# A change to a kernel

A Trainium2 kernel in raw Bass. Each change is traced through the code before it is run; then its result is given, and at the end why.

## The inputs

From the reference program:

~~~python
D_MODEL = 1024
BATCH = 1
SEQ = 512
DEPTH = 1
N_MEM = 256
XATTN_HEADS = 4
XATTN_HEAD_DIM = D_MODEL // XATTN_HEADS
D_FF = 2816
GLA_HEADS = 4
GLA_DK = 64
GLA_DV = 128
GLA_KEY_W = GLA_HEADS * GLA_DK
GLA_VAL_W = GLA_HEADS * GLA_DV
GATE_RANK = 16
GATE_TAU = 16.0
CHUNK = 64
CONV_W = 512
CONV_K = 3
D_MIX = GLA_VAL_W + CONV_W
EPS = 1e-6
IN_SPLITS = (GLA_KEY_W, GLA_KEY_W, GLA_VAL_W, GLA_VAL_W, GATE_RANK, GATE_RANK,
             CONV_W, CONV_W, CONV_W)
D_IN = sum(IN_SPLITS)
DEPTH_2 = 2
N_MIXERS = 2
N_META = 16
N_HEADS = 16
QK_NOPE_DIM = 64
QK_ROPE_DIM = 32
QK_HEAD_DIM = QK_NOPE_DIM + QK_ROPE_DIM
V_HEAD_DIM = 64
Q_LORA_RANK = 384
KV_LORA_RANK = 256
ROPE_THETA = 10000.0
Q_BLOCK = 128
POOL_WINDOWS = (2, 4, 8, 16)
N_POOL_GROUPS = len(POOL_WINDOWS)
POOL_GROUP_DIM = D_MODEL // N_POOL_GROUPS
CONV_WIDTH = 3
NORM_EPS = 1e-6
N_MLA_LAYERS = len(range(0, DEPTH_2, N_MIXERS))
N_POOL_LAYERS = DEPTH_2 - N_MLA_LAYERS
_drawn_inputs = setup_inputs
def setup_inputs(seed=0):
    out = dict(first_inputs(seed))
    for name, value in second_inputs(seed + 1).items():
        if name != "x":
            out[name + "_2"] = value
    return out
def setup_inputs(seed=0):
    import zlib
    import numpy as np
    out = dict(_drawn_inputs(seed))
    spreads = {}
    factors = {'ffn1_norm': 3.031,
     'gla_norm': 5.481,
     'conv_b': 3.444,
     'xattn_norm': 8.0,
     'mem_norm': 7.861,
     'ffn2_norm': 5.431,
     'ffn_conv_b_2': 5.291}
    for name, (base, spread) in spreads.items():
        noise = np.random.default_rng([zlib.crc32(name.encode()), seed]).standard_normal(out[name].shape)
        drawn = base * np.exp(spread * noise) if base else spread * noise
        out[name] = __import__('jax').numpy.asarray(drawn.astype(out[name].dtype))
    for name, factor in factors.items():
        out[name] = (out[name] * factor).astype(out[name].dtype)
    return out
~~~

## The kernel

This version passes the check below. Parts that the changes do not touch are left out, as marked.

~~~python
from contextlib import ExitStack
import numpy as np
import concourse.bass as bass
from concourse import mybir
F32 = mybir.dt.float32
F32R = mybir.dt.float32r
U32 = mybir.dt.uint32
ALU = mybir.AluOpType
ACT = mybir.ActivationFunctionType
AX = mybir.AxisListType
P = 128
D = 1024
KD = D // P
S1 = 512
META = 16
# ... lines 16 to 21 left out
FT = F // P
# ... lines 23 to 26 left out
GH, GDK, GDV, CHUNK = 4, 64, 128, 64
NCH = S1 // CHUNK
MH, NOPE, ROPE, VD = 16, 64, 32, 64
# ... lines 30 to 32 left out
RAW, SPLIT = 4, 2
SLOT = 8 * P
# ... lines 35 to 56 left out
    same = (p // CHUNK) == (f // CHUNK)
# ... lines 58 to 85 left out
    def inc(self, ins, key):
        self.done += 1
        assert self.order[key] == self.done, (key, self.done)
        ins.then_inc(self.sem, 1)
    def wait(self, eng, key):
        eng.wait_ge(self.sem, self.order[key])
class Unit:
    def __init__(self, kt, cols, src, form=None):
        self.kt, self.cols, self.src, self.form = kt, cols, src, form
# ... lines 95 to 103 left out
def program(nc, ctx, A, out):
# ... lines 105 to 112 left out
    w_hi = sb("w_hi", [P, SPLIT, SLOT], F32R)
    w_lo = sb("w_lo", [P, SPLIT, SLOT], F32R)
# ... lines 115 to 156 left out
    kst_tok = sb("kst_tok", [P, 4, 4, P], scope=mix)
    v_tok = sb("v_tok", [P, 4, GH * GDV], scope=mix)
# ... lines 159 to 163 left out
    dec = sb("dec", [P, 4, NCH], scope=mix)
# ... lines 165 to 174 left out
    state = sb("state", [P, 4, NCH, GDV], scope=mix_c)
    att = sb("att", [P, 2, 2, S1], scope=mix_c)
# ... lines 177 to 229 left out
    lo_done = sem("lo_done")
    unit_summed = sem("unit_summed")
    unit_read = sem("unit_read")
    x_hi = sem("x_hi")
    x_lo = sem("x_lo")
# ... lines 235 to 266 left out
    act_mix = Signal(sem("act_mix"))
    dve_mix = Signal(sem("dve_mix"))
# ... lines 269 to 295 left out
    def straight(view, kt, width=P, form=None):
        return Unit(kt, width, lambda i, v=view: v, form)
# ... lines 298 to 341 left out
    FLAT = []
# ... lines 343 to 374 left out
    def sp_unit(sp, n, it, u):
        if n >= RAW or not (isinstance(it, int) and it == 0):
            sp.wait_ge(lo_done, halves(n, it, 1 - RAW, 0))
        sp.dma_start(raw_view(n, u), u.src(it)).then_inc(raw_loaded[n % RAW], 16)
    def walk(eng, step):
        n = 0
        for s in SEGS:
            if isinstance(s, Loop):
                for j, u in enumerate(s.units):
                    step(eng, n + j, 0, u)
                if s.count > 1:
                    with eng.Fori(1, s.count) as it:
                        for j, u in enumerate(s.units):
                            step(eng, n + j, it, u)
                n += 4 * s.count
            else:
                step(eng, n, 0, s)
                n += 1
            yield n
    def pool_unit(pool, n, it, u):
        pieces = hi_lo_pieces(n, u, w_lo)
        for i, (d, r, h) in enumerate(pieces):
# ... lines 397 to 399 left out
            if u.form is None:
                ins.then_inc(lo_done, 1)
        if u.form is not None:
            ins.then_inc(lo_done, 2)
    def act_hi(act, n, it, u):
        act.wait_ge(raw_loaded[n % RAW], 16 * (n // RAW + 1) if isinstance(it, int) and it == 0
                    else 16 * it + 16 * (n // RAW + 1))
        if n >= SPLIT or not (isinstance(it, int) and it == 0):
            act.wait_ge(unit_summed, later(n, it, 1 - SPLIT))
        for d, r, _ in hi_lo_pieces(n, u, w_hi):
# ... lines 410 to 415 left out
    def hi_to(act, n):
        while hi_next[0] <= min(n, NUNITS - 1):
            act_hi(act, hi_next[0], 0, FLAT[hi_next[0]])
# ... lines 419 to 434 left out
    def pe_unit(pe, n, it, u, ahi, alo, outs, ready=None, cols0=0, signal=True, wait=True, ks=None):
# ... lines 436 to 438 left out
        s = n % SPLIT
        there = 0
        for k in ks or range(u.kt):
            need = 1 if k < u.kt // 2 else 2
            if need > there:
                pe.wait_ge(lo_done, halves(n, it, 0, need))
                there = need
            if ready:
                ready(k)
            c0 = k * u.cols + cols0
            wh, wl = w_hi[:, s, c0:c0 + P], w_lo[:, s, c0:c0 + P]
            for ps, c, w in outs:
                nc.tensor.matmul(ps, wh, ahi(k)[:, c:c + w], start=(k == 0), stop=False)
            for ps, c, w in outs:
                nc.tensor.matmul(ps, wh, alo(k)[:, c:c + w], start=False, stop=False)
            for ps, c, w in outs:
                ins = nc.tensor.matmul(ps, wl, ahi(k)[:, c:c + w], start=False, stop=(k == u.kt - 1))
        if signal:
            ins.then_inc(unit_summed, 1)
    def outs_of(pair, blk):
        return [(PS[pair][:, c, 0:w], c0, w) for c, c0, w in chunks(blk)]
    def pe_norm(pe, s, pair, blk):
        pe.wait_ge(acc_done, KD * s + KD)
        for ps, c, w in outs_of(pair, blk):
            ins = nc.tensor.matmul(ps, ones, acc[:, c:c + w], start=True, stop=True)
        return ins
    def pe_square(pe, s, pair, blk, k):
        pe.wait_ge(sq_done, KD * s + k + 1)
        for ps, c, w in outs_of(pair, blk):
            ins = nc.tensor.matmul(ps, ones, sq[:, k % 2, c:c + w], start=(k == 0), stop=(k == KD - 1))
        ins.then_inc(acc_done, 1)
    def pe_first_unit(pe, n, s, d, blk, free):
# ... lines 471 to 473 left out
        def ready(k):
            if k:
                pe_square(pe, s, pair, blk, k - 1)
            pe.wait_ge(x_lo, KD * d + k + 1)
        pe_unit(pe, n, 0, FLAT[n], lambda k: hi(k, blk), lambda k: lo(k, blk), outs_of(n % 4, blk), ready)
# ... lines 479 to 481 left out
        def link(ins):
            n[0] += 1
            ins.then_inc(sm, 1)
            eng.wait_ge(sm, n[0])
# ... lines 486 to 489 left out
    D_FFN1, D_MIX, D_MIXO, D_XAT, D_XATO, D_FFN2, D_MLA, D_CF0, D_POOL, D_CF1 = range(10)
# ... lines 491 to 493 left out
    act_end.declare(*[("diag", m) for m in range(KD)], ("x_out", 0), "root")
# ... lines 495 to 513 left out
        nc.scalar.activation(hi(m, blk), xt(m, blk), ACT.Identity, scale=gain(m)).then_inc(x_hi, 1)
# ... lines 515 to 518 left out
    def dve_split(dve, d, m, blk, gain):
        dve.wait_ge(x_hi, m + (KD * d + 1))
        nc.vector.scalar_tensor_tensor(lo(m, blk), xt(m, blk), gain(m), hi(m, blk).bitcast(F32), ALU.mult,
                                       ALU.subtract).then_inc(x_lo, 1)
    def dve_acc(dve, s, m, j, w):
# ... lines 524 to 526 left out
        else:
            dve.wait_ge(acc_done, m + KD * s)
            nc.vector.tensor_tensor(acc[:, 0:w], acc[:, 0:w], sq[:, j % 2, 0:w], ALU.add).then_inc(acc_done, 1)
# ... lines 530 to 542 left out
    def newton(link, r, v, t, s, last=None):
        link(nc.vector.tensor_tensor(t, s, s, ALU.mult))
        link(nc.vector.scalar_tensor_tensor(t, t, -0.5, v, ALU.mult, ALU.mult))
        (last or link)(nc.vector.scalar_tensor_tensor(r, t, 1.5, s, ALU.add, ALU.mult))
    def dve_norm(dve, link, s, pair, blk, rc=0):
# ... lines 548 to 552 left out
        if rc:
            link(nc.vector.tensor_scalar(ms[:, w:w + rc], PS[pair][:, 1, 0:rc], 1.0 / D, EPS, ALU.mult, ALU.add))
        nc.vector.tensor_scalar(sv(ms[:, 0:w], blk), psv(pair, blk), 1.0 / D, EPS, ALU.mult, ALU.add).then_inc(norm_ms, 1)
# ... lines 556 to 567 left out
    def row_loads():
        loads = []
        for g, group in enumerate(GROUP_ROWS):
# ... lines 571 to 580 left out
    def act_start(act):
# ... lines 582 to 584 left out
        for to, v in ROW_LOADS[1:ACT_ROWS]:
            act.dma_start(to, v).then_inc(rows_in, 16)
# ... lines 587 to 609 left out
    def pe_rows(pe):
        pe.wait_ge(rest_in, 16)
        pe.wait_ge(rows_in, 16 * (len(ROW_LOADS) - 1))
        for g, n in enumerate(GROUP_SIZES):
            ins = nc.tensor.transpose(PS[g // 4][:, 1, (g % 4) * P:(g % 4) * P + n], rows[0:n, g, :], ident[0:n, 0:n])
        turned.inc(ins, "cols")
    def dve_rows(dve, link):
        turned.wait(dve, "cols")
        for g, n in enumerate(GROUP_SIZES):
# ... lines 619 to 625 left out
        link(nc.vector.tensor_reduce(meta_sq[:, :], meta_t[:, :, :].rearrange("p k t -> p t k"), AX.X, ALU.add))
# ... lines 627 to 641 left out
    def pe_ffn(pe, name, blk, inv, s, d):
        n = PHASE[name]
        for pi, (f0, nt) in enumerate(PARTS):
            def up(it, n=n, pi=pi):
                for j in range(4):
# ... lines 647 to 650 left out
                    ready = None
                    if begin and j == 0:
                        ready = lambda k: pe.wait_ge(x_lo, KD * d + k + 1)
                    if begin and j == 3:
                        pe.wait_ge(norm_ms, s + 1)
                    pe_unit(pe, n + j, it, FLAT[n + j], lambda k: hi(k, blk), lambda k: lo(k, blk),
                            outs_of((n + j) % 4, blk), ready)
# ... lines 658 to 665 left out
            def down(it, n=n, f0=f0, nt=nt):
# ... lines 667 to 669 left out
                for j, k0, k1 in steps:
                    ready = None
                    if first(it) and j == 0:
                        ready = lambda k: pe.wait_ge(hid_lo, inv * FT + f0 + k + 1)
                    pe_unit(pe, n + j, it, FLAT[n + j], lambda k: h_hi[:, k, 0:width(blk)],
                            lambda k: h_lo[:, k, 0:width(blk)], outs_of((n + j) % 4, blk), ready,
# ... lines 676 to 678 left out
    def act_ffn(act, name, blk, inv, s, after):
# ... lines 680 to 682 left out
        for pi, (f0, nt) in enumerate(PARTS):
            count = nt // 2
            def look(it, n, j, count):
                if static(it):
                    if n + j + 2 + 4 * it < NUNITS:
                        act_hi(act, n + j + 2, it, FLAT[n + j + 2 + 4 * it])
                else:
                    act_hi(act, n + j + 2, it, FLAT[n + (j + 2) % 4])
# ... lines 691 to 733 left out
    def dve_ffn(dve, link, name, blk, inv, s, after):
# ... lines 735 to 743 left out
        for pi, (f0, nt) in enumerate(PARTS):
            def up(it, n=n, f0=f0):
                for a in range(2):
                    g = (inv * FT + f0 + a) + 2 * it
                    f = (f0 + a) + 2 * it
                    for b, (buf, cv_) in enumerate(((g_buf, g_conv), (u_buf, u_conv))):
                        m = n + 2 * a + b
                        dst = buf[:, 2:2 + w] if blk > 1 else buf[:, 0:w]
                        dve.wait_ge(unit_summed, later(m, it, 1))
                        nc.vector.tensor_tensor(sv(dst, blk), psv(m % 4, blk), r, ALU.mult).then_inc(unit_read, 1)
                        if blk > 1:
# ... lines 755 to 757 left out
                            nc.vector.scalar_tensor_tensor(cv_[:, 0:w], buf[:, 1:1 + w], tap(inv - 2, 1, ft), cv_[:, 0:w],
                                                           ALU.mult, ALU.add).then_inc(conv_mid, 1)
                            dve.wait_ge(conv_mid, ci)
                            nc.vector.scalar_tensor_tensor(cv_[:, 0:w], buf[:, 0:w], tap(inv - 2, 0, ft), cv_[:, 0:w],
                                                           ALU.mult, ALU.add).then_inc(conv_done, 1)
# ... lines 763 to 776 left out
            def down(it, n=n, pi=pi, n_down=n_down):
                for j in range(4):
                    m = j + 4 * it
                    dve.wait_ge(unit_summed, later(n, it, j + 1))
                    ps = psv((n + j) % 4, blk)
                    if pi:
                        dve.wait_ge(unit_read, later(n_down, it, j + 1))
                    if blk == 1:
                        nc.vector.scalar_tensor_tensor(xt(m, 1), ps, 0.5, xt(m, 1), ALU.mult, ALU.add).then_inc(unit_read, 1)
                    elif pi == 0:
                        nc.vector.tensor_copy(sv(M[:, m, 0:w], blk), ps).then_inc(unit_read, 1)
                    else:
                        nc.vector.tensor_tensor(sv(M[:, m, 0:w], blk), ps, sv(M[:, m, 0:w], blk), ALU.add).then_inc(unit_read, 1)
# ... lines 790 to 797 left out
    def dve_post(dve, link, i, s, n, gain, d_next=None, g_next=None, blk_next=2):
        dve_norm(dve, link, s, n % 4, 2)
        for k in range(KD + 3):
# ... lines 801 to 805 left out
            if 1 <= k <= KD:
                dve.wait_ge(post_scaled, KD * i + k)
                nc.vector.tensor_tensor(X[:, k - 1, :], X[:, k - 1, :], post_t[:, (k - 1) % 3, 0:S2],
                                        ALU.add).then_inc(post_added, 1)
# ... lines 810 to 853 left out
    def act_out(act):
# ... lines 855 to 857 left out
        act_end.inc(act_rsqrt(act, sd[:, 0:S1 // P], ms[:, 0:S1 // P]), "root")
    def dve_out(dve, link):
        nt = S1 // P
        for t in (1, 2, 3):
            turned.wait(dve, ("x_out", t))
            dve_end.inc(nc.vector.tensor_copy(by_half(out_tok[:, t, :]), PS[pair_of(t)][:, :, :]), ("x_out", t))
            if t == 1:
                turned.wait(dve, "sums")
                dve_end.inc(nc.vector.tensor_scalar(ms[:, 0:nt], PS[0][:, 0, 0:nt], 1.0 / D, EPS, ALU.mult, ALU.add), "ms")
        act_end.wait(dve, "root")
        newton(link, rn[:, 0:nt], ms[:, 0:nt], rt[:, 0:nt], sd[:, 0:nt])
        dve_end.wait(dve, ("x_out", 3))
        for t in OUT_ORDER:
            turned.wait(dve, ("m_out", t))
            nc.vector.scalar_tensor_tensor(by_half(out_tok[:, t, :]), PS[pair_of(t)][:, :, :], rn[:, t:t + 1],
# ... lines 873 to 894 stand in the diff
        def unit(j, ready=None):
            pe_unit(pe, n + j, 0, FLAT[n + j], H, L, outs_of((n + j) % 4, 1), ready)
        unit(0, lambda k: pe.wait_ge(x_lo, KD * D_MIX + k + 1))
        pr_ = (n + 3) % 4
        pe.wait_ge(unit_read, n)
        pe_norm(pe, S_MIX, pr_, 1)
        for t in range(4):
            ins = nc.tensor.matmul(PS[pr_][:, 1, t:t + 1], acc[:, t * P:(t + 1) * P], ones[:, 0:1], start=True, stop=True)
        ins.then_inc(norm_sum, 1)
        unit(1)
        unit(2)
# ... lines 906 to 908 left out
        for i in range(4):
            ins = nc.tensor.matmul(SIDE[i], gate_w[:, i * P:(i + 1) * P], zz[:, :], start=True, stop=True)
        pe_mix.inc(ins, "lg")
        unit(3)
        unit(4)
        act_mix.wait(pe, "abs")
        dve_mix.wait(pe, ("min", 3))
        for i in range(4):
            m = n + 5 + i
            s = m % SPLIT
            for kk in range(2):
                pe.wait_ge(lo_done, 2 * m + kk + 1)
                k = 2 * i + kk
                wh, wl = w_hi[:, s, kk * 512:(kk + 1) * 512], w_lo[:, s, kk * 512:(kk + 1) * 512]
                for t in range(4):
                    xh, xl = H(k)[:, t * P:(t + 1) * P], L(k)[:, t * P:(t + 1) * P]
                    nc.tensor.matmul(SIDE[t], xh, wh, start=(k == 0), stop=False)
                    nc.tensor.matmul(SIDE[t], xh, wl, start=False, stop=False)
                    ins = nc.tensor.matmul(SIDE[t], xl, wh, start=False, stop=(k == KD - 1))
            ins.then_inc(unit_summed, 1)
        for j in range(4):
            unit(9 + j)
        pe.wait_ge(unit_read, n + 9)
        dve_mix.wait(pe, ("kst", 1))
        for i in range(4):
            for t in range(4):
                ins = nc.tensor.transpose(SIDE[i][:, t * P:(t + 1) * P], t3[:, i, t * P:(t + 1) * P], ident)
            pe_mix.inc(ins, ("kt", i))
        for j in range(4):
            for jj in range(2 if j < 4 else 0):
# ... lines 939 to 956 stand in the diff
                i = 2 * d + h // 2
                for t in range(4):
                    ins = nc.tensor.matmul(SIDE[2 * (h % 2) + d][:, t * P:(t + 1) * P], k_in[p0:p0 + GDK, i, t * P:(t + 1) * P],
                                           q_in[p0:p0 + GDK, i, t * P:(t + 1) * P], start=True, stop=True)
            pe_mix.inc(ins, ("att", h))
        def output(h):
            p0 = GDK * (h % 2)
            pe.wait_ge(unit_read, n + 22 + h)
            dve_mix.wait(pe, ("att", h))
            bank = PS[(n + 21 + h) % 4][:, 0, :]
            for t in range(4):
                o = bank[:, t * P:(t + 1) * P]
                v = v_tok[:, t, h * GDV:(h + 1) * GDV]
                nc.tensor.matmul(o, v, att[:, h % 2, 0, t * P:(t + 1) * P], start=True, stop=False)
                pieces = [(0, 2 * t), (0, 2 * t + 1), (1, 2 * t), (1, 2 * t + 1)]
                pieces = [(d, c) for d, c in pieces if not (d == 0 and c == 0) and not (d == 1 and c == NCH - 1)]
                for d, c in pieces:
                    i = 2 * d + h // 2
                    nc.tensor.matmul(bank[:, c * CHUNK:(c + 1) * CHUNK], state[p0:p0 + GDK, i, c, :],
                                     q_in[p0:p0 + GDK, i, c * CHUNK:(c + 1) * CHUNK], start=False, stop=False)
                ins = nc.tensor.matmul(o, v, att[:, h % 2, 1, t * P:(t + 1) * P], start=False, stop=True)
            pe_mix.inc(ins, ("o", h))
        def output_norm(h):
# ... lines 980 to 1019 stand in the diff
    def act_mixer(act):
        n = PHASE["mix"]
        hi_to(act, n + 2)
        dve_mix.wait(act, "gz")
        act.dma_start(gate_w[0:16, 0:256], A["gate_fwd_w"][0]).then_inc(small_in, 16)
        act.dma_start(gate_w[16:32, 256:512], A["gate_bwd_w"][0]).then_inc(small_in, 16)
        act_sqrt(act, S_MIX, S1 + 4)
        hi_to(act, n + 4)
        pe_mix.wait(act, "lg")
        link = lambda ins: act_link(act, ins)
        gb = [column("gate_fwd_b" if i < 2 else "gate_bwd_b", 0, i % 2) for i in range(4)]
        for i in range(3):
            dve_mix.wait(act, ("min", i))
            link(nc.scalar.activation(t1[:, i, :], SIDE[i], ACT.Abs, bias=gb[i]))
        dve_mix.wait(act, ("min", 3))
        act_mix.inc(nc.scalar.activation(t1[:, 3, :], SIDE[3], ACT.Abs, bias=gb[3]), "abs")
# ... lines 1036 to 1044 left out
        link(nc.scalar.activation(dec[:, :, :], tot[:, :, :], ACT.Exp, scale=1.0 / 16))
# ... lines 1046 to 1054 left out
        for i in range(4):
            pe_mix.wait(act, ("kt", i))
            act_mix.inc(nc.scalar.activation(kst_tok[:, i, :, :], SIDE[i].rearrange("p (t f) -> p t f", t=4), ACT.Copy),
# ... lines 1058 to 1063 left out
                                             scale=column("conv_w", (0, 1), j), bias=column("conv_b", 0, j)), ("tap", j))
        hi_to(act, n + 23)
        def square(h):
            pe_mix.wait(act, ("o", h))
            act_mix.inc(nc.scalar.activation(osq[h], PS[(n + 21 + h) % 4][:, 0, :], ACT.Square), ("osq", h))
        def root(h):
            dve_mix.wait(act, ("oms", h))
            act_mix.inc(act_rsqrt(act, OSD[h], OMS[h]), ("osd", h))
        def split(h):
            dve_mix.wait(act, ("y", h))
# ... lines 1074 to 1095 stand in the diff
        act_out_units(act, n + W_OUT, S_XAT)
    def act_out_units(act, n, s):
        for m in range(KD):
            hi_to(act, n + m + 2)
            act.wait_ge(unit_read, n + m + 1)
            act_square(act, s, m, m, xt(m, 1), S1)
    def dve_out_units(dve, n, s):
        for m in range(KD):
            dve.wait_ge(unit_summed, n + m + 1)
            nc.vector.tensor_tensor(xt(m, 1), PS[(n + m) % 4][:, 0, :], xt(m, 1), ALU.add).then_inc(unit_read, 1)
            dve_acc(dve, s, m, m, S1)
    def act_split_all(act, d, gain, n):
        act.wait_ge(unit_summed, n)
# ... lines 1109 to 1113 left out
    def dve_mixer(dve, link):
        n = PHASE["mix"]
        R = rn[:, 0:S1]
        def summed(j):
            dve.wait_ge(unit_summed, n + j + 1)
# ... lines 1119 to 1121 left out
        dve.wait_ge(unit_summed, n)
# ... lines 1123 to 1125 left out
        for t in range(2):
            nc.vector.scalar_tensor_tensor(qs[:, t, :], summed(1 + t), float(GDK ** -0.5), R, ALU.mult,
                                           ALU.mult).then_inc(unit_read, 1)
        pe_mix.wait(dve, "lg")
        for i in range(4):
            dve_mix.inc(nc.vector.tensor_scalar(t2[:, i, :], SIDE[i], column("gate_fwd_b" if i < 2 else "gate_bwd_b", 0, i % 2),
                                                0.0, ALU.add, ALU.min), ("min", i))
# ... lines 1133 to 1138 left out
        for i in range(4):
            rev = slice(None) if i < 2 else slice(None, None, -1)
            ins = nc.vector.tensor_tensor_scan(t1[:, i, :][:, rev], reset, t2[:, i, :][:, rev], 0.0, ALU.mult, ALU.add)
# ... lines 1142 to 1145 left out
        link(nc.vector.tensor_copy(tot[:, 0:2, :], t1[:, 0:2, CHUNK - 1::CHUNK]))
        link(nc.vector.tensor_copy(tot[:, 2:4, :], t1[:, 2:4, 0::CHUNK]))
        dve_mix.inc(nc.vector.tensor_tensor(t2[:, :, :].rearrange("p i (c t) -> p (i c) t", t=CHUNK),
                                            tot[:, :, :].rearrange("p i c -> p (i c)").to_broadcast([P, 4 * NCH, CHUNK]),
                                            t1[:, :, :].rearrange("p i (c t) -> p (i c) t", t=CHUNK), ALU.subtract), "diff")
# ... lines 1151 to 1164 left out
        dve.wait_ge(unit_summed, n + 9)
        for t in range(4):
            nc.vector.tensor_scalar(v_tok[:, t, :], SIDE[t], rn[:, S1 + t:S1 + t + 1], None, ALU.mult).then_inc(unit_read, 1)
        for j in range(4):
            if j >= 2:
                act_mix.wait(dve, ("r", j - 2))
            nc.vector.tensor_tensor(mtmp[:, j % 2, :], summed(9 + j), R, ALU.mult).then_inc(unit_read, 1)
        def states(i):
            pe_mix.wait(dve, ("ds", i))
# ... lines 1174 to 1192 stand in the diff
                states(0)
        states(1)
        act_mix.wait(dve, ("r", 3))
        for j in range(4):
            if j >= 2:
                dve_mix.wait(dve, ("u", j - 2))
            nc.vector.tensor_tensor(mtmp[:, j % 2, :], summed(17 + j), R, ALU.mult).then_inc(unit_read, 1)
            dve.wait_ge(unit_read, n + 18 + j)
            dve_mix.inc(nc.vector.tensor_tensor(cu[:, j, 1:S1 + 1], mtmp[:, j % 2, :], cv[:, j, :], ALU.mult), ("u", j))
# ... lines 1202 to 1217 stand in the diff
        dve_mix.inc(nc.vector.memset(att[:, :, :, :], 0.0), "attz")
        dve_mix.wait(dve, "attz")
        def masked(h):
            pe_mix.wait(dve, ("att", h))
            if h >= 2:
                pe_mix.wait(dve, ("o", h - 2))
            for d in range(2):
                mask = const[:, (C_MF, C_MB)[d]:(C_MF, C_MB)[d] + P].bitcast(U32)
                for t in range(4):
                    ins = nc.vector.copy_predicated(att[:, h % 2, d, t * P:(t + 1) * P], mask,
                                                    SIDE[2 * (h % 2) + d][:, t * P:(t + 1) * P])
                    if not (d == 1 and t == 3):
                        link(ins)
            dve_mix.inc(ins, ("att", h))
        def lower(h):
            src = o_gla[:, h % 2, :] if h < 4 else cv[:, h - 4, :]
            dve.wait_ge(x_hi, KD * D_MIXO + MIXO_ORDER.index(h) + 1)
            nc.vector.tensor_tensor(lo(h, 1), src, hi(h, 1).bitcast(F32), ALU.subtract).then_inc(x_lo, 1)
        def mean(h):
            pe_mix.wait(dve, ("osum", h))
            dve_mix.inc(nc.vector.tensor_scalar(OMS[h], SIDE[h], 1.0 / GDV, EPS, ALU.mult, ALU.add), ("oms", h))
        def normed(h):
            act_mix.wait(dve, ("osd", h))
            newton(link, OSD[h], OMS[h], rt[:, 0:S1], OSD[h])
            if h >= 2:
                dve.wait_ge(x_lo, KD * D_MIXO + MIXO_ORDER.index(h - 2) + 1)
            dve_mix.inc(nc.vector.scalar_tensor_tensor(o_gla[:, h % 2, :], PS[(n + 21 + h) % 4][:, 0, :],
# ... lines 1245 to 1271 stand in the diff
                 *[x for i in range(16) for x in (([("s", i + 2)] if i < 14 else []) + [("t", i)]
                                                  + ([("pv", i // 4 - 1)] if i % 4 == 0 and i else []))], ("pv", 3))
    act_x.declare(*[(a, k) for k in range(KD) for a in ("mhi", "msq")], "msd", ("p", 0), ("p", 1),
                  *[x for i in range(16) for x in ((("tc", i),) if i >= 14 else (("tc", i), ("p", i + 2)))])
    dve_x.declare(*[(a, k) for k in range(KD) for a in ("mlo", "macc")], "mms", "mrn", ("max", 0),
                  *[x for i in range(16) for x in ((("pn", i),) if i == 15 else (("max", i + 1), ("pn", i)))])
    XS = [PS[0][:, 0, 0:MEM], PS[0][:, 1, 0:MEM], PS[1][:, 0, 0:MEM]]
    XT = PS[1][:, 1, 0:MEM]
    def pe_xat(pe):
        n = PHASE["xat"]
        H, L = (lambda k: hi(k, 1)), (lambda k: lo(k, 1))
        MHI, MLO = (lambda k: m_hi[:, k, :]), (lambda k: m_lo[:, k, :])
        pe.wait_ge(x_loaded, 16 * (S1 // P + 1))
        for k in range(KD):
# ... lines 1286 to 1288 left out
            for t in range(2):
                ins = nc.tensor.transpose(SIDE[k % 4][:, t * P:(t + 1) * P], mem_in[:, t, k * P:(k + 1) * P], ident)
            pe_x.inc(ins, ("mt", k))
        for j in range(KD):
            pe_unit(pe, n + j, 0, FLAT[n + j], MHI, MLO, [(PS[(n + j) % 4][:, 0, 0:MEM], 0, MEM)],
                    (lambda k: dve_x.wait(pe, ("mlo", k))) if j == 0 else None)
            if j == 0:
                dve_x.wait(pe, ("macc", KD - 1))
                nc.tensor.matmul(SIDE[3][:, 0:MEM], ones, m_acc[:, :], start=True, stop=True)
                for t in range(2):
                    ins = nc.tensor.matmul(SIDE[3][:, MEM + t:MEM + t + 1], m_acc[:, t * P:(t + 1) * P], ones[:, 0:1],
# ... lines 1300 to 1302 left out
        for j in range(KD):
            m = n + KD + j
            s, hf = m % SPLIT, j // 4
            for kk in range(2):
                pe.wait_ge(lo_done, 2 * m + kk + 1)
                k = 2 * (j % 4) + kk
                wh, wl = w_hi[:, s, kk * 512:(kk + 1) * 512], w_lo[:, s, kk * 512:(kk + 1) * 512]
                for t in range(2):
                    xh, xl = m_hi[:, k, t * P:(t + 1) * P], m_lo[:, k, t * P:(t + 1) * P]
                    nc.tensor.matmul(SIDE[2 * hf + t], xh, wh, start=(k == 0), stop=False)
                    nc.tensor.matmul(SIDE[2 * hf + t], xh, wl, start=False, stop=False)
                    ins = nc.tensor.matmul(SIDE[2 * hf + t], xl, wh, start=False, stop=(k == KD - 1))
            ins.then_inc(unit_summed, 1)
# ... lines 1316 to 1319 left out
        for j in range(KD):
            if j == 3:
                pe.wait_ge(norm_ms, S_XAT + 1)
            pe_unit(pe, n + j, 0, FLAT[n + j], H, L, outs_of((n + j) % 4, 1),
                    (lambda k: pe.wait_ge(x_lo, KD * D_XAT + k + 1)) if j == 0 else None)
# ... lines 1325 to 1341 left out
        def values(h):
            act_x.wait(pe, ("tc", 4 * h + 3))
            if h >= 2:
                pe.wait_ge(x_lo, KD * D_XATO + 2 * (h - 2) + 2)
# ... lines 1346 to 1359 left out
        pe.wait_ge(x_lo, KD * (D_XATO + 1))
        for j in range(KD):
            pe_unit(pe, n + j, 0, FLAT[n + j], H, L, outs_of((n + j) % 4, 1))
    def act_xat(act):
        n = PHASE["xat"]
        for k in range(KD):
            pe_x.wait(act, ("mt", k))
            act_x.inc(nc.scalar.activation(m_hi[:, k, :], SIDE[k % 4][:, 0:MEM], ACT.Identity, scale=G_MEM(k)), ("mhi", k))
            if k >= 2:
                dve_x.wait(act, ("macc", k - 2))
            act_x.inc(nc.scalar.activation(m_sq[:, k % 2, :], SIDE[k % 4][:, 0:MEM], ACT.Square), ("msq", k))
# ... lines 1371 to 1411 left out
    def dve_xat(dve, link):
        n = PHASE["xat"]
        for k in range(KD):
            act_x.wait(dve, ("msq", k))
            dve_x.inc(nc.vector.scalar_tensor_tensor(m_lo[:, k, :], SIDE[k % 4][:, 0:MEM], G_MEM(k), m_hi[:, k, :].bitcast(F32),
# ... lines 1417 to 1419 left out
            else:
                dve_x.wait(dve, ("macc", k - 1))
                dve_x.inc(nc.vector.tensor_tensor(m_acc[:, :], m_acc[:, :], m_sq[:, k % 2, :], ALU.add), ("macc", k))
        pe_x.wait(dve, "msum")
        dve_x.inc(nc.vector.tensor_scalar(m_ms[:, :], SIDE[3][:, 0:MEM + 2], 1.0 / D, EPS, ALU.mult, ALU.add), "mms")
# ... lines 1425 to 1428 left out
        for j in range(KD):
            dve.wait_ge(unit_summed, n + j + 1)
            nc.vector.tensor_tensor(xk[:, j, :], PS[(n + j) % 4][:, 0, 0:MEM], m_rn[:, 0:MEM], ALU.mult).then_inc(unit_read, 1)
        for hf in range(2):
            dve.wait_ge(unit_summed, n + KD + 4 * hf + 4)
            for t in range(2):
                for c in range(2):
                    nc.vector.tensor_scalar(xv[:, t, hf * 512 + c * 256:hf * 512 + (c + 1) * 256],
                                            SIDE[2 * hf + t][:, c * 256:(c + 1) * 256], m_rn[:, MEM + t:MEM + t + 1], None,
# ... lines 1438 to 1440 left out
        for j in range(KD):
            dve.wait_ge(unit_summed, n + j + 1)
# ... lines 1443 to 1452 left out
        def lower(h):
            for dt in range(2):
                dve.wait_ge(x_hi, KD * D_XATO + 2 * h + dt + 1)
                nc.vector.tensor_tensor(lo(2 * h + dt, 1), PS[2 + h % 2][:, dt, :], hi(2 * h + dt, 1).bitcast(F32),
                                        ALU.subtract).then_inc(x_lo, 1)
        maximum(0)
        for i in range(16):
# ... lines 1460 to 1462 left out
            if i % 4 == 2 and i > 4:
                lower(i // 4 - 1)
        lower(3)
        dve_out_units(dve, n, S_FFN2)
        dve_split_all(dve, D_FFN2, G_FFN2)
    def fin_gain(m):
        return fin_g[:, m:m + 1] if static(m) else fin_g[:, bass.ds(m, 1)]
# ... lines 1470 to 1475 left out
    def dve_fin_split(dve, m, j):
# ... lines 1477 to 1481 left out
        nc.vector.scalar_tensor_tensor(XLO[:, m, META:S2], xt(m, 1), fin_gain(m), XHI[:, m, META:S2].bitcast(F32), ALU.mult,
                                       ALU.subtract).then_inc(x_lo, 1)
# ... lines 1484 to 1493 left out
    def dve_fin(dve, link):
        dve.wait_ge(norm_sum, len([x for x in range(S_FIN + 1) if x not in PE_SUMMED]))
        fin_sum = PS[(PHASE["mla"] + 2) % 4][:, 0, :]
        nc.vector.tensor_scalar(fin_ms, fin_sum, 1.0 / D, EPS, ALU.mult, ALU.add).then_inc(norm_ms, 1)
# ... lines 1498 to 1501 left out
        for k in range(KD):
            dve.wait_ge(sq_done, KD * S_MLA + k + 1)
            to = acc[:, META:S2]
            if k == 0:
                nc.vector.tensor_copy(to, sq[:, 0, 0:S1]).then_inc(acc_done, 1)
            else:
                dve.wait_ge(acc_done, KD * S_MLA + k)
                nc.vector.tensor_tensor(to, to, sq[:, k % 2, 0:S1], ALU.add).then_inc(acc_done, 1)
        dve.wait_ge(norm_sum, len([x for x in range(S_MLA + 1) if x not in PE_SUMMED]))
        nc.vector.scalar_tensor_tensor(two(ms[:, 0:S2]), psv((PHASE["mla"] + 3) % 4, 2), 1.0 / D, two(ms[:, 0:S2]), ALU.mult,
                                       ALU.add).then_inc(norm_ms, 1)
# ... lines 1513 to 1537 left out
    class Job:
        def __init__(self, unit, kind, at, last):
            self.unit, self.kind, self.at, self.last = unit, kind, at, last
    def kv_jobs(t):
        at = [("k", (a, c)) for a in range(2) for c in range(2)] + [("v", (0, 1)), ("v", (2, 3)), ("v", (4,))]
        return [Job(3 * t + 1, kind, (t,) + x if kind == "k" else (t, x), i == len(at) - 1) for i, (kind, x) in enumerate(at)]
# ... lines 1544 to 1561 left out
        at = JOBS.index(job)
        return JOB_BANKS[at % len(JOB_BANKS)] if at < len(FIRST_JOBS) else JOB_BANKS[0]
    def job_wait(eng, job, n, signal, unit_signal):
        if job.last:
            eng.wait_ge(unit_signal, n + job.unit + 1)
# ... lines 1567 to 1637 left out
    def pe_mla(pe):
        n = PHASE["mla"]
        for j in range(6):
# ... lines 1641 to 1646 left out
            pe_unit(pe, n + j, 0, FLAT[n + j], lambda k: hi(k, 2), lambda k: lo(k, 2), outs_of((n + j) % 4, 2),
                    (lambda k: pe.wait_ge(x_lo, KD * D_MLA + k + 1)) if j == 0 else None)
# ... lines 1649 to 1656 left out
        for pair, src in ((0, acc), (1, r_kv)):
            for ps, c, w in outs_of(pair, 2):
                nc.tensor.matmul(ps, ones, src[:, c:c + w], start=True, stop=True)
# ... lines 1660 to 1664 left out
        for ps, c, w in outs_of(3, 2):
            ins = nc.tensor.matmul(ps, const[NOPE:, C_DUP:C_DUP + P], q4[NOPE:, 1, c:c + w], start=True, stop=True)
        pe_m.inc(ins, "dup")
        dve_m.wait(pe, "kvms")
        for i, job in enumerate(FIRST_JOBS):
# ... lines 1670 to 1701 left out
    def pe_mla_out(pe, n, j, ks):
# ... lines 1703 to 1707 left out
        pe_unit(pe, n + j, 0, FLAT[n + j], lambda k: hi(k, 2), lambda k: lo(k, 2), outs_of(out_pair(j), 2),
                signal=ks[-1] == KD - 1, wait=ks[0] == 0, ks=ks)
    def pe_job(pe, n, job):
        at = JOBS.index(job)
        before = at - (len(JOB_BANKS) if at < len(FIRST_JOBS) else 1)
        if before >= 0:
            job_wait(pe, JOBS[before], n, job_read, unit_read)
        m = n + job.unit
        pe.wait_ge(lo_done, 2 * (m + 1))
        s, bank = m % SPLIT, job_bank(job)
        if job.kind == "v":
            for i, j in enumerate(job.at[1]):
                for k in range(2):
                    c0 = (2 + k) * 2 * P
                    wh, wl = w_hi[:, s, c0:c0 + 2 * P], w_lo[:, s, c0:c0 + 2 * P]
                    for w, x, st, sp_ in ((wh, ckv_hi, k == 0, False), (wl, ckv_hi, False, False), (wh, ckv_lo, False, k == 1)):
                        ins = nc.tensor.matmul(bank[:, i * 256:(i + 1) * 256], x[:, k, j * P:(j + 1) * P], w, start=st, stop=sp_)
        else:
            _, a, c = job.at
            x_hi_, x_lo_, kt = (cq_hi, cq_lo, 3) if job.kind == "q" else (ckv_hi, ckv_lo, 2)
            for k in range(kt):
                c0 = (2 * k + a) * P
                wh, wl = w_hi[:, s, c0:c0 + P], w_lo[:, s, c0:c0 + P]
                for w, x, st, sp_ in ((wh, x_hi_, k == 0, False), (wh, x_lo_, False, False), (wl, x_hi_, False, k == kt - 1)):
                    ins = nc.tensor.matmul(bank[:, 0:CW], w, x[:, k, c * CW:(c + 1) * CW], start=st, stop=sp_)
        if job.last:
            ins.then_inc(unit_summed, 1)
        else:
            job_summed.inc(ins, (job.kind, job.at))
    def pe_scores(pe, n, h, g):
        if g == 0:
            pe.wait_ge(unit_read, n + q_jobs(h // 2)[0].unit + 1)
# ... lines 1740 to 1747 left out
        def masked(j, c0, c1, at, stop):
            return nc.tensor.matmul(PLACE[j][:, c0:c1], m0, m1[:, at:at + c1 - c0], start=False, stop=stop)
        if g == 0:
# ... lines 1751 to 1754 left out
            masked(4, KEYS[4] - P, 512, 0, True)
            masked(4, 512, KEYS[4], 512 - (KEYS[4] - P), False)
            masked(2, KEYS[2] - P, KEYS[2], 0, False)
            ins = masked(1, KEYS[1] - P, KEYS[1], 0, True)
        else:
            product(3, 0, KEYS[3], True)
            product(0, 0, KEYS[0], False)
            masked(3, KEYS[3] - P, KEYS[3], 0, False)
# ... lines 1763 to 1766 left out
        at = 512 * (h % 2) if j < 4 else 0
# ... lines 1768 to 1779 left out
    def pe_values(pe, n, y):
# ... lines 1781 to 1785 left out
        if j == 4 and p % 2 == 0:
            pe.wait_ge(unit_read, n + kv_jobs(p // 2)[0].unit + 1)
        act_m.wait(pe, ("tc", 2 * y + 1))
        nq = META if j == 0 else P
        for i in range(j + 1):
            for a in range(2):
                h, p0 = 2 * p + a, VD * a
# ... lines 1793 to 1843 left out
        for at in PROBS_FIRST:
# ... lines 1845 to 1860 left out
    def dve_mla(dve, link):
        n = PHASE["mla"]
        R = rn[:, 0:S2]
        for t in range(5):
            dve.wait_ge(unit_summed, n + t + 1)
# ... lines 1866 to 1877 left out
        dve.wait_ge(unit_summed, n + 6)
# ... lines 1879 to 1911 left out
        def lower(p, part):
            at, src = evacuated(part)
            act_m.wait(dve, ("oh", p, part))
            dve_m.inc(nc.vector.tensor_tensor(XLO[:, p, at], src, XHI[:, p, at].bitcast(F32), ALU.subtract), ("ol", p, part))
# ... lines 1916 to 1919 left out
        for at in SCALED_FIRST:
# ... lines 1921 to 1936 left out
        for m in range(KD):
            dve.wait_ge(unit_summed, n + m + 1)
            nc.vector.tensor_copy(two(M[:, m, :]), psv(out_pair(m), 2)).then_inc(unit_read, 1)
            dve_acc(dve, S_MLAP, m, m, S2)
    def dve_job(dve, n, job):
        job_wait(dve, job, n, job_summed, unit_summed)
        bank, r = job_bank(job), []
# ... lines 1944 to 1947 left out
        elif job.kind == "k":
            t, a, c = job.at
            cols_ = slice(c * CW, (c + 1) * CW)
            for i in range(2):
                p0 = NOPE * i
# ... lines 1953 to 1973 left out
    def pe_pool(pe):
# ... lines 1975 to 1978 left out
        for g in range(4):
            pe.wait_ge(lo_done, 2 * (n + g + 1))
            s = (n + g) % SPLIT
            pe.wait_ge(x_lo, KD * D_POOL + 2 * g + 2)
            for mt in range(2):
# ... lines 1984 to 1986 left out
                for k in range(2):
                    c0 = k * 256 + mt * P
                    wh, wl = w_hi[:, s, c0:c0 + P], w_lo[:, s, c0:c0 + P]
# ... lines 1990 to 1992 left out
            ins.then_inc(unit_summed, 1)
# ... lines 1994 to 1996 left out
    def act_pool(act):
        n = PHASE["pool"]
        def evacuate(g):
            act.wait_ge(unit_summed, n + g + 1)
# ... lines 2001 to 2014 left out
    def window_sums(add, a, dst, win):
        src, span, turn = a, 1, 0
        while span < win:
            to, lo_ = dst[turn], 2 * span - 1
# ... lines 2019 to 2026 left out
    def dve_pool(dve, link):
# ... lines 2028 to 2031 left out
        nc.vector.tensor_scalar(two(ms[:, 0:S2]), psv(SUMS, 2), 1.0 / D, EPS, ALU.mult, ALU.add).then_inc(norm_ms, 1)
# ... lines 2033 to 2051 left out
    def _(sp):
# ... lines 2053 to 2056 left out
        def step(sp, n, it, u):
            sp_unit(sp, n, it, u)
            if static(it) and n == RAW - 1:
                for to, v in ROW_LOADS[ACT_ROWS:]:
                    sp.dma_start(to, v).then_inc(rows_in, 16)
# ... lines 2062 to 2069 left out
    def _(pool):
        def step(pool, n, it, u):
# ... lines 2072 to 2110 left out
        link = step_link(dve, dve_step)
# ... lines 2112 to 2145 left out
~~~

## The check

Each version is built for the chip and then run in the instruction-level simulator with its race detector on. The run must end, and the outputs must be finite and agree with the reference within bounds. A version can fail by a data race, a semaphore race, a deadlock, NaN or inf, wrong values, a read of memory that it has not written, or a refusal by the build. The simulator fills memory that was never written with NaN and refuses most reads of bytes that still belong to an earlier tile. The race detector takes semaphore waits and drains, with what follows from them, as order. Queue order serves between TensorE's matmuls and transposes, except in the row-tile case below; on another engine it does not order a compute instruction's write after an earlier compute instruction's read, whatever the distance. It also counts as data races, when nothing orders them, two engines on one PSUM bank and 32-partition quadrant, reads included; two matmuls from different row tiles of one tiling mode into one bank and quadrant; and two Pool instructions in which different Q7 cores both read or both write the same 16 partitions, the cores being counted from each operand's start partition. A wait on an engine's compute instruction covers its earlier compute instructions. Most reads of SBUF or PSUM bytes last written under another tensor's name are refused, padding included.

## Change 1, to the kernel above

~~~diff
--- before.py
+++ after.py
@@ -873,22 +873,21 @@
                                            by_half(out_tok[:, t, :]), ALU.mult, ALU.add).then_inc(out_ready, 1)
     pe_mix.declare("lg", *[("kt", i) for i in range(4)], *[("ds", i) for i in range(4)],
                    ("att", 0), ("att", 1), ("o", 0), ("att", 2), ("o", 1), ("att", 3),
-                   ("osum", 0), ("o", 2), ("osum", 1), ("o", 3), ("osum", 2), ("osum", 3))
+                   ("osum", 0), ("osum", 1), ("o", 2), ("osum", 2), ("o", 3), ("osum", 3))
     act_mix.declare("abs", "exp", "ln", "eq", "es", "ek", *[("r", j) for j in range(4)], *[("ktc", i) for i in range(4)],
                     *[("tap", j) for j in range(4)],
-                    ("osq", 0), ("osq", 1), ("osd", 0), ("osq", 2), ("osd", 1), ("osq", 3), ("osd", 2), ("osd", 3))
+                    ("osq", 0), ("osq", 1), ("osd", 0), ("osd", 1), ("osq", 2), ("osd", 2), ("osq", 3), ("osd", 3))
     dve_mix.declare("gz", *[("min", i) for i in range(4)], "scan", "diff", ("qin", 0), ("qin", 1), ("kst", 0), ("kst", 1),
                     ("kin", 0), ("kin", 1), ("state", 0), ("state", 1),
                     ("u", 0), ("u", 1), ("state", 2), ("u", 2), ("u", 3), ("state", 3),
-                    "attz", ("att", 0), ("att", 1), ("c", 0), ("c", 1), ("att", 2), ("c", 2), ("att", 3),
-                    ("oms", 0), ("oread", 0), ("y", 0), ("c", 3), ("oms", 1), ("oms", 2), ("oread", 1), ("y", 1), ("oms", 3),
-                    ("oread", 2), ("y", 2), ("oread", 3), ("y", 3))
+                    "attz", ("att", 0), ("att", 1), ("c", 0), ("c", 1), ("att", 2), ("att", 3), ("c", 2),
+                    ("oms", 0), ("oread", 0), ("y", 0), ("oms", 1), ("oread", 1), ("y", 1), ("c", 3), ("oms", 2),
+                    ("oread", 2), ("y", 2), ("oms", 3), ("oread", 3), ("y", 3))
     W_OUT = 25
     SIDE = [PS[i][:, 1, :] for i in range(4)]
     MIXO_ORDER = [4, 5, 6, 7, 0, 1, 2, 3]
-    def side_of(c):
-        at = c // 2
-        return SIDE[2 * (c % 2) + at // 2][:, at % 2 * 256:(at % 2 + 1) * 256]
+    def side_of(i, c):
+        return SIDE[2 * (i % 2) + c // 4][:, c % 4 * GDV:(c % 4 + 1) * GDV]
     def pe_mixer(pe):
         n = PHASE["mix"]
         H, L = (lambda k: hi(k, 1)), (lambda k: lo(k, 1))
@@ -939,18 +938,21 @@
                 unit(13 + 2 * j + jj)
             if j == 0:
                 act_mix.wait(pe, ("ktc", 3))
-            else:
-                dve_mix.wait(pe, ("state", j - 1))
+            elif j >= 2:
+                dve_mix.wait(pe, ("state", j - 2))
             for c in (range(0, NCH - 1) if j < 2 else range(1, NCH)):
                 p0 = CHUNK * (c % 2)
-                ins = nc.tensor.matmul(side_of(c), kst_tok[p0:p0 + CHUNK, j, c // 2, :],
-                                       v_tok[p0:p0 + CHUNK, c // 2, (j % 2) * 256:(j % 2 + 1) * 256], start=True, stop=True)
+                for a in range(2):
+                    v0 = (j % 2) * 2 * GDV + a * GDV
+                    ins = nc.tensor.matmul(side_of(j, c)[GDK * a:GDK * (a + 1), :],
+                                           kst_tok[p0:p0 + CHUNK, j, c // 2, GDK * a:GDK * (a + 1)],
+                                           v_tok[p0:p0 + CHUNK, c // 2, v0:v0 + GDV], start=True, stop=True)
             pe_mix.inc(ins, ("ds", j))
         dve_mix.wait(pe, ("kin", 1))
         def scores(h):
             p0 = GDK * (h % 2)
             if h < 2:
-                dve_mix.wait(pe, ("state", 3))
+                dve_mix.wait(pe, ("state", 2 + h))
             else:
                 dve_mix.wait(pe, ("att", h - 2))
             for d in range(2):
@@ -980,40 +982,48 @@
             act_mix.wait(pe, ("osq", h))
             dve_mix.wait(pe, ("att", 2 if h < 2 else 3))
             pe_mix.inc(nc.tensor.matmul(SIDE[h], ones, osq[h], start=True, stop=True), ("osum", h))
+        unit(21)
         scores(0)
         scores(1)
-        unit(21)
         unit(22)
         output(0)
         scores(2)
-        unit(23)
         output(1)
         scores(3)
+        unit(23)
         output_norm(0)
+        output_norm(1)
+        output(2)
         unit(24)
-        output(2)
-        output_norm(1)
+        output_norm(2)
         output(3)
-        output_norm(2)
-        output_norm(3)
-        for j in range(KD):
+        m = n + W_OUT
+        dve_mix.wait(pe, ("oread", 1))
+        pe.wait_ge(unit_read, m - 2)
+        pe.wait_ge(lo_done, 2 * (m + 2))
+        for at in range(KD):
+            pe.wait_ge(x_lo, KD * D_MIXO + at + 1)
+            for j in range(2):
+                pe_out_tile(pe, m + j, H, L, 1, at)
+            if at == 0:
+                output_norm(3)
+        for j in range(2, KD):
             m = n + W_OUT + j
             if j < 4:
                 dve_mix.wait(pe, ("oread", j))
-            pe_unit_order(pe, m, H, L, 1, lambda at: pe.wait_ge(x_lo, KD * D_MIXO + at + 1) if j == 0 else None)
-    def pe_unit_order(pe, n, ahi, alo, blk, ready):
-        u = FLAT[n]
-        pe.wait_ge(unit_read, n - 3)
-        pe.wait_ge(lo_done, 2 * (n + 1))
-        s = n % SPLIT
-        for at, k in enumerate(MIXO_ORDER):
-            ready(at)
-            wh, wl = w_hi[:, s, k * P:(k + 1) * P], w_lo[:, s, k * P:(k + 1) * P]
-            for ps, c, w in outs_of(n % 4, blk):
-                nc.tensor.matmul(ps, wh, ahi(k)[:, c:c + w], start=(at == 0), stop=False)
-                nc.tensor.matmul(ps, wh, alo(k)[:, c:c + w], start=False, stop=False)
-                ins = nc.tensor.matmul(ps, wl, ahi(k)[:, c:c + w], start=False, stop=(at == u.kt - 1))
-        ins.then_inc(unit_summed, 1)
+            pe.wait_ge(unit_read, m - 3)
+            pe.wait_ge(lo_done, 2 * (m + 1))
+            for at in range(KD):
+                pe_out_tile(pe, m, H, L, 1, at)
+    def pe_out_tile(pe, n, ahi, alo, blk, at):
+        k, s = MIXO_ORDER[at], n % SPLIT
+        wh, wl = w_hi[:, s, k * P:(k + 1) * P], w_lo[:, s, k * P:(k + 1) * P]
+        for ps, c, w in outs_of(n % 4, blk):
+            nc.tensor.matmul(ps, wh, ahi(k)[:, c:c + w], start=(at == 0), stop=False)
+            nc.tensor.matmul(ps, wh, alo(k)[:, c:c + w], start=False, stop=False)
+            ins = nc.tensor.matmul(ps, wl, ahi(k)[:, c:c + w], start=False, stop=(at == KD - 1))
+        if at == KD - 1:
+            ins.then_inc(unit_summed, 1)
     osq = [o_sq[:, h % 2, :] for h in range(4)]
     OMS = [ms[:, 0:S1], ms[:, 0:S1], att[:, 0, 0, :], att[:, 1, 0, :]]
     OSD = [sd[:, 0:S1], sd[:, 0:S1], att[:, 0, 1, :], att[:, 1, 1, :]]
@@ -1074,22 +1084,22 @@
             nc.scalar.activation(hi(h, 1), o_gla[:, h % 2, :], ACT.Copy).then_inc(x_hi, 1)
         hi_to(act, n + 24)
         square(0)
+        square(1)
         hi_to(act, n + 25)
-        square(1)
         root(0)
+        root(1)
+        square(2)
         hi_to(act, n + 26)
-        square(2)
         act.wait_ge(unit_summed, n + W_OUT)
         for j in range(4):
             dve_mix.wait(act, ("c", j))
             nc.scalar.activation(hi(4 + j, 1), cv[:, j, :], ACT.Copy).then_inc(x_hi, 1)
+        root(2)
         split(0)
-        root(1)
+        split(1)
         square(3)
-        root(2)
-        split(1)
+        split(2)
         root(3)
-        split(2)
         split(3)
         act.wait_ge(x_lo, KD * (D_MIXO + 1))
         act.dma_start(mem_in[:, :, :], A["mem"][0].rearrange("(t p) d -> p t d", p=P)).then_inc(x_loaded, 16)
@@ -1174,19 +1184,15 @@
             order = range(0, NCH - 1) if i < 2 else range(NCH - 1, 0, -1)
             step = 1 if i < 2 else -1
             for at, c in enumerate(order):
-                for a in range(2):
-                    p0 = GDK * a
-                    ds = side_of(c)[p0:p0 + GDK, a * GDV:(a + 1) * GDV]
-                    to = state[p0:p0 + GDK, i, c + step, :]
-                    if at == 0:
-                        ins = nc.vector.tensor_copy(to, ds)
-                    else:
-                        ins = nc.vector.scalar_tensor_tensor(to, state[p0:p0 + GDK, i, c, :], dec[p0:p0 + GDK, i, c:c + 1], ds,
-                                                             ALU.mult, ALU.add)
-                    if at == NCH - 2 and a == 1:
-                        dve_mix.inc(ins, ("state", i))
-                    else:
-                        link(ins)
+                ds, to = side_of(i, c), state[:, i, c + step, :]
+                if at == 0:
+                    ins = nc.vector.tensor_copy(to, ds)
+                else:
+                    ins = nc.vector.scalar_tensor_tensor(to, state[:, i, c, :], dec[:, i, c:c + 1], ds, ALU.mult, ALU.add)
+                if at == NCH - 2:
+                    dve_mix.inc(ins, ("state", i))
+                else:
+                    link(ins)
         for j in range(4):
             nc.vector.tensor_tensor(cv[:, j, :], summed(13 + j), R, ALU.mult).then_inc(unit_read, 1)
             if j == 1:
@@ -1202,16 +1208,17 @@
             if j == 1:
                 states(2)
         states(3)
-        for j in range(4):
+        def side_taps(j):
             act_mix.wait(dve, ("tap", j))
             link(nc.vector.scalar_tensor_tensor(cv[:, j, :], cu[:, j, 0:S1], column("conv_w", (0, 0), j), cv[:, j, :],
                                                 ALU.mult, ALU.add))
             link(nc.vector.scalar_tensor_tensor(cv[:, j, :], cu[:, j, 2:S1 + 2], column("conv_w", (0, 2), j), cv[:, j, :],
                                                 ALU.mult, ALU.add))
-        def convolved(j):
+        def gated(j):
             if j >= 2:
                 dve_mix.wait(dve, ("c", j - 2))
             nc.vector.tensor_tensor(mtmp[:, j % 2, :], summed(21 + j), R, ALU.mult).then_inc(unit_read, 1)
+        def convolved(j):
             dve.wait_ge(unit_read, n + 22 + j)
             dve_mix.inc(nc.vector.tensor_tensor(cv[:, j, :], mtmp[:, j % 2, :], cv[:, j, :], ALU.mult), ("c", j))
         pe_mix.wait(dve, ("kt", 3))
@@ -1245,27 +1252,35 @@
                                                        column("gla_norm", 0, h), OSD[h], ALU.mult, ALU.mult), ("oread", h))
             dve_mix.wait(dve, ("oread", h))
             dve_mix.inc(nc.vector.tensor_tensor(o_gla[:, h % 2, :], o_gla[:, h % 2, :], r_act[:, h, :], ALU.mult), ("y", h))
+        gated(0)
         masked(0)
         masked(1)
+        side_taps(0)
+        side_taps(1)
+        gated(1)
         convolved(0)
         convolved(1)
+        side_taps(2)
+        side_taps(3)
         masked(2)
+        masked(3)
+        gated(2)
         convolved(2)
-        masked(3)
         mean(0)
         normed(0)
+        mean(1)
+        normed(1)
+        gated(3)
         convolved(3)
+        mean(2)
         for j in range(4):
             lower(4 + j)
         lower(0)
-        mean(1)
-        mean(2)
-        normed(1)
+        lower(1)
+        normed(2)
         mean(3)
-        normed(2)
-        lower(1)
+        lower(2)
         normed(3)
-        lower(2)
         lower(3)
         dve_out_units(dve, n + W_OUT, S_XAT)
     pe_x.declare(*[("mt", k) for k in range(KD)], "msum", ("s", 0), ("s", 1),
~~~

### Trace

1. The diff, hunk by hunk.
 - Declarations: new orders for `pe_mix`, `act_mix` and `dve_mix`. `side_of(i, c)` now picks the SIDE bank from `i % 2` and `c // 4`, with 128 columns per chunk.
 - State products in `pe_mixer`: each 128x256 product becomes two of 64 output partitions by 128 columns. The wait becomes `("state", j - 2)` from j = 2. `scores(h)` waits on `("state", 2 + h)`.
 - PE tail: `unit(21)` moves forward, the other units and norms are reordered, and output units 25 and 26 are interleaved by `pe_out_tile`.
 - `act_mixer`: new order of square, root, split and `hi_to`.
 - `states(i)`: one 128-partition DVE operation per chunk.
 - DVE tail: `convolved` is split into `gated` and `convolved`, `side_taps(j)` is called singly, and the order changes.

2. Signal orders. `inc` asserts `self.order[key] == self.done`.
 - PE emits att0, att1, o0, att2, o1, att3, osum0, osum1, o2, osum2, o3, osum3, which is the declared list.
 - ACT emits osq0, osq1, osd0, osd1, osq2, osd2, osq3, osd3, also as declared.
 - DVE emits att0, att1, c0, c1, att2, att3, c2, then oms, oread and y for 0 and for 1, then c3, oms2, oread2, y2, oms3, oread3, y3. This equals the declaration, so no assertion fires.

3. Operands of the new products. The output is `side_of(j, c)[GDK * a:GDK * (a + 1), :]`, that is, partitions 0 to 63 or 64 to 127 and 128 fp32 columns (512 bytes) inside one 2 KiB bank. The stationary operand is `kst_tok[p0:p0 + CHUNK, j, c // 2, 64a:64a+64]` and the moving one `v_tok[p0:p0 + CHUNK, c // 2, v0:v0 + GDV]`. Both start at p0 = 0 or 64. For j = 1, a = 1, v0 = 256 + 128 = 384, ending at 512, the width of `v_tok`. Shapes and starts are legal.

4. Is every DVE state read backed by a write? For i = 0, c runs 0 to 6 on both sides. For i = 2, PE writes c = 1..7 and DVE reads 7 down to 1. Both halves a = 0 and 1 are written before `("ds", j)`, so the full 128-partition `ds` exists. `state[:, i, c + step, :]` spans 1..7 or 6..0, as before.

5. Bank reuse between PE and DVE. j = 0 uses SIDE[0] and SIDE[1]; j = 1 uses SIDE[2] and SIDE[3]; j = 2 returns to the first pair after `("state", 0)`, and j = 3 to the second after `("state", 1)`. `scores(0)` writes SIDE[0] and SIDE[1] after `("state", 2)`, and `scores(1)` writes the other pair after `("state", 3)`. The removed wait at j = 1 is therefore harmless between these two engines, since the earlier ACT copies out of SIDE are covered by `("ktc", 3)` at j = 0.

6. Do the products order among themselves on PE? Run j = 0.
 - c = 0: p0 = 0, rows 0-63. Outputs go to SIDE[0], columns 0:128, partitions 0-63 and then 64-127.
 - c = 1: p0 = 64, rows 64-127. `side_of(0, 1)` is SIDE[0 + 1 // 4] = SIDE[0], columns 128:256, the same partitions.
 - c = 2 is in SIDE[0] from row 0; c = 3 is in SIDE[0] from row 64.
 - c = 4 is in SIDE[1] from row 0, c = 5 in SIDE[1] from row 64, and c = 6, the last, in SIDE[1] from row 0.
 The pair (c = 0, a = 0) and (c = 1, a = 0) has one tiling mode, 64 rows by 64 columns, different row tiles, one bank and quadrants 0 and 1. Disjoint columns do not help: the Trainium skill's PSUM page says two TensorE writes from different row tiles of one tiling mode into one bank and quadrant collide, and software must synchronise them. No wait stands inside the `for c` or `for a` loop, and the only increment, `pe_mix.inc(ins, ("ds", j))`, comes after both. Queue order does not serve across row tiles.

7. What did the removed mapping give? The old `SIDE[2 * (c % 2) + at // 2]` put even c (row tile 0) in SIDE[0] or SIDE[1] and odd c (row tile 64) in SIDE[2] or SIDE[3]. No bank received both row tiles within one j. The new mapping keys on i % 2 and loses that. The same happens in a middle trip, j = 2: c = 1 (row 64) and c = 2 (row 0) both fall in SIDE[0]. In j = 3, c = 6 (row 0) and c = 7 (row 64) share SIDE[3]. `scores(h)` keeps its own separation by `2 * (h % 2) + d`.

8. Could the run stop earlier in a deadlock? The tail was walked.
 - `unit(23)` precedes `output_norm(0)`. ACT reaches `root(0)` after `hi_to(act, n + 25)`, which needs unit 23 summed. No cycle.
 - `unit(24)` follows `output(2)`, whose `unit_read` of n + 24 is met by `gated(2)`, placed after `masked(3)`. `scores(3)` is already issued by then.
 - ACT's `square(2)` needs o2, issued before `unit(24)`; `hi_to(act, n + 26)` then needs unit 24, which is next on PE.
 - `output(3)` needs `unit_read` n + 25 from `gated(3)`, after `normed(1)`, which needs osd1. ACT gives osd1 before `square(2)`.
 - `output_norm(3)` after at = 0 needs osq3. ACT gives it after `split(1)`, which needs only y1, already produced.
 No cycle appears.

9. Buffer reuse in the tail. Units 25 and 26 write the banks of o0 and o1; `("oread", 1)` also covers oread0. `unit_read >= m - 2` = n + 23 is the need of unit 26. The `osq` slot 0 is rewritten after o2, which follows osum0; slot 1 after o3, which follows osum1. `OMS[2]` lies in `att[:, 0, 0, :]`, written after osum2, which follows o2. The shared `sd` is rewritten by `root(1)` after oms1, itself after oread0. These hold.

10. Weighing. The build assertions and waits are consistent, and the tail reorder is ordered. The fault expected first is in the state products: in j = 0, adjacent chunks from row tiles 0 and 64 write the same quadrants of SIDE[0] with nothing between them, on every schedule. The forecast is that the race detector reports a PSUM bank conflict there.

Verdict before the run: it fails with a data race (chance of passing: 4 in 100).

### Result

The version failed with a data race.

~~~text
PsumBankConflict: PSUM bank conflict (core 0): PE WRITE(PS0) and the earlier PE WRITE(PS0) both use PSUM bank 1, partitions 0-31, and nothing orders them: the earlier instruction is PE instruction #2025 and engine PE is only synchronized with PE instructions through #1976. PSUM collision: two Tensor Engine matmuls from different row tiles (stationary operands at SBUF partitions 0 and 64, tiling mode 64x64) write the same PSUM bank quadrant (partitions 0-63 and 0-63) without ordering. The PE array runs different row tiles of one tiling mode concurrently; on trn2 this is NRT error 1004 (PSUM_COLLISION) at 4 or more fp32 columns per matmul and silently wrong sums at 1-2 columns.
Prior Instruction I-8230 :  PE Matmult wait:S[act_mix]>=14 out=[dt.float32@PS0_set+512:[[1024, 64], [1, 128]]] in=[dt.float32@v_tok_set:[[2048, 64], [1, 128]], dt.float32@kst_tok_set:[[2048, 64], [1, 64]]] start_tensor_calc=True stop_tensor_calc=True tile_size=(64, 64) tile_position=(0, 0) 
Current Instruction I-8232 :  PE Matmult out=[dt.float32@PS0_set+640:[[1024, 64], [1, 128]]] in=[dt.float32@v_tok_set+131072:[[2048, 64], [1, 128]], dt.float32@kst_tok_set+131072:[[2048, 64], [1, 64]]] start_tensor_calc=True stop_tensor_calc=True tile_size=(64, 64) tile_position=(64, 0) 
~~~

## Trying a fix

Step 6 found this fault: I-8230 is c = 0, a = 0 from row 0 at PS0+512, and I-8232 is c = 1, a = 0 from row 64 at PS0+640. A repair can keep row tiles in separate banks; keying `side_of` on `c % 2` serves both engines.

~~~diff
--- before.py
+++ after.py
@@ -888,5 +888,5 @@
     MIXO_ORDER = [4, 5, 6, 7, 0, 1, 2, 3]
     def side_of(i, c):
-        return SIDE[2 * (i % 2) + c // 4][:, c % 4 * GDV:(c % 4 + 1) * GDV]
+        return SIDE[2 * (i % 2) + c % 2][:, c // 2 * GDV:(c // 2 + 1) * GDV]
     def pe_mixer(pe):
         n = PHASE["mix"]
~~~

Even chunks now write only the first bank of each pair, odd chunks only the second, so each bank sees one row tile for every j. At most four 128-column chunks fill its 512 columns. The pair for each j is unchanged, so the waits for `("state", j - 2)` and `("state", 2 + h)` still cover reuse. The remaining risk is a fault in the reordered tail or in a left-out line; the printed waits there appear sufficient. Chance of passing: 88 in 100.

The patched version passed the check.

The run confirms that the conflict is gone and that the reordered tail passes the same check; the patched version was not run on a chip. The patch cures the fault by placement, with no wait added. It keeps the two-half products, the 128-partition `states(i)` and the wait on `("state", j - 2)`, and gives up no part of the change. The printed lines show no other place to mend.

## Why change 1 failed

The deciding rule is stated by the message and by the Trainium skill's PSUM page: different row tiles of one tiling mode may not write one bank and quadrant unordered, and disjoint columns do not separate them. Before the change, the `2 * (c % 2)` in `side_of(c)` kept the row tiles in separate banks. A chip would be harmed: the same page measured error 1004 at 4 or more fp32 columns, and each product here has 128 (this kernel on a chip: not run).

The trace in hindsight. Step 6 decided it, by running consecutive chunks by hand and looking for a wait between them. Step 7 holds too: it named the protection that the new mapping lost. The patched version keeps the reordered tail, so its pass supports steps 8 and 9 on deadlock and buffer reuse for the checker. Those steps lean partly on left-out lines, such as the opening lines of `pe_unit`. The trace named no second fault, and the run of the patched version showed none.

To carry over. When a change remaps which PSUM bank a matmul on part of the array's rows writes, list the operand start partition, the bank and the output quadrants for consecutive trips; different row tiles of one tiling mode (here those at 0 and 64) need different banks or quadrants, or a wait or an explicit drain between them, even with disjoint columns.
